# A change to a kernel

A Trainium2 kernel in raw Bass. Each change is traced through the code before it is run; then its result is given, and at the end why.

## The inputs

From the reference program:

~~~python
D_MODEL = 1024
BATCH = 1
SEQ = 256
DEPTH = 1
CHUNK = 64
N_LEFT_CHUNKS = 8
BAND = (N_LEFT_CHUNKS + 1) * CHUNK
ATT_HEADS = 8
HEAD_DIM = 64
ATT_WIDTH = ATT_HEADS * HEAD_DIM
MAX_REL = 128
SGU_BLOCK = 128
SGU_GROUPS = 8
SGU_WIDTH = 512
SGU_GROUP_DIM = SGU_WIDTH // SGU_GROUPS
IN_WIDTH = 3 * ATT_WIDTH + 2 * SGU_WIDTH
N_BRANCHES = 2
N_EXPERTS = 32
TOP_K = 4
D_EXPERT = D_MODEL
SWIGLU_LIMIT = 7.0
SWIGLU_ALPHA = 1.702
EXPERT_BLOCK = 256
N_MOD = 6
EPS = 1e-6
kernel_name = "hybrid_chunk_attn_gmlp_moe_block"
_drawn_inputs = setup_inputs
def setup_inputs(seed: int = 0) -> dict:
    key = jax.random.key(seed)
    ks = jax.random.split(key, 26)
    L, D = DEPTH, D_MODEL
    def nrm(k, shape, scale):
        return jax.random.normal(k, shape, jnp.float32) * scale
    return {
        "x": nrm(ks[0], (BATCH, SEQ, D), 1.0),
        "c": nrm(ks[1], (BATCH, D), 1.0),
        "w_ada": nrm(ks[2], (L, D, N_MOD * D), D ** -0.5),
        "b_ada": nrm(ks[3], (L, N_MOD * D), 0.02),
        "g_pre_mix": 1.0 + nrm(ks[4], (L, D), 0.05),
        "g_post_mix": 1.0 + nrm(ks[5], (L, D), 0.05),
        "w_in": nrm(ks[6], (L, D, IN_WIDTH), D ** -0.5),
        "rel_bias": nrm(ks[7], (L, ATT_HEADS, 2 * MAX_REL + 1), 0.5),
        "sgu_ln_g": 1.0 + nrm(ks[8], (L, SGU_WIDTH), 0.05),
        "sgu_ln_b": nrm(ks[9], (L, SGU_WIDTH), 0.02),
        "w_spatial": nrm(ks[10], (L, SGU_GROUPS, SGU_BLOCK, SGU_BLOCK), 0.5 * SGU_BLOCK ** -0.5),
        "b_spatial": 1.0 + nrm(ks[11], (L, SGU_GROUPS, SGU_BLOCK), 0.1),
        "w_branch_a": nrm(ks[12], (L, ATT_WIDTH, D), ATT_WIDTH ** -0.5),
        "w_branch_b": nrm(ks[13], (L, SGU_WIDTH, D), SGU_WIDTH ** -0.5),
        "w_gate": nrm(ks[14], (L, D, N_BRANCHES * D), D ** -0.5),
        "b_gate": nrm(ks[15], (L, N_BRANCHES * D), 0.02),
        "w_out": nrm(ks[16], (L, D, D), D ** -0.5),
        "g_pre_ffn": 1.0 + nrm(ks[17], (L, D), 0.05),
        "g_post_ffn": 1.0 + nrm(ks[18], (L, D), 0.05),
        "w_router": nrm(ks[19], (L, D, N_EXPERTS), D ** -0.5),
        "b_router": nrm(ks[20], (L, N_EXPERTS), 0.01),
        "w_gate_up": nrm(ks[21], (L, N_EXPERTS, D, 2 * D_EXPERT), D ** -0.5),
        "b_gate_up": nrm(ks[22], (L, N_EXPERTS, 2 * D_EXPERT), 0.02),
        "w_down": nrm(ks[23], (L, N_EXPERTS, D_EXPERT, D), D_EXPERT ** -0.5),
        "b_down": nrm(ks[24], (L, N_EXPERTS, D), 0.02),
    }
def setup_inputs(seed=0):
    import zlib
    import numpy as np
    out = dict(_drawn_inputs(seed))
    spreads = {}
    factors = {'b_gate': 4.127, 'b_gate_up': 6.096, 'b_down': 8.0, 'sgu_ln_g': 3.2, 'sgu_ln_b': 3.494}
    for name, (base, spread) in spreads.items():
        noise = np.random.default_rng([zlib.crc32(name.encode()), seed]).standard_normal(out[name].shape)
        drawn = base * np.exp(spread * noise) if base else spread * noise
        out[name] = __import__('jax').numpy.asarray(drawn.astype(out[name].dtype))
    for name, factor in factors.items():
        out[name] = (out[name] * factor).astype(out[name].dtype)
    return out
~~~

## The kernel

This version passes the check below. Parts that the changes do not touch are left out, as marked.

~~~python
from contextlib import ExitStack
import concourse.bass as bass
from concourse import mybir
ALU = mybir.AluOpType
ACT = mybir.ActivationFunctionType
F32 = mybir.dt.float32
I32 = mybir.dt.int32
BF16 = mybir.dt.bfloat16
AX = mybir.AxisListType
P = 128
TOK, D = 256, 1024
TT = TOK // P
KD = D // P
AW = 512
KA = AW // P
HEADS, HD = 8, 64
NREL = 257
GROUPS = 8
NMOD = 6
NEXP, TOPK = 32, 4
# ... lines 21 to 26 left out
LIMIT, ALPHA, EPS = 7.0, 1.702, 1e-6
# ... lines 28 to 30 left out
BW = 3 * P
# ... lines 32 to 42 stand in the diff
RUN = (NEXP - FIXED) // 4
# ... lines 44 to 46 left out
def page_of(name, part=0, half=0):
    return [n for n, pg in enumerate(PAGES) if pg[1:] == (name, part, half)][0]
def consumed(n):
# ... lines 50 to 61 stand in the diff
    with ExitStack() as ctx:
# ... lines 63 to 66 left out
        def sem(name):
            return ctx.enter_context(nc.semaphore(name))
        arena = sb("arena", [P, 11 * PAGE])
        def page(n, cols=PAGE):
            return arena[:, n * PAGE:n * PAGE + cols]
# ... lines 72 to 78 stand in the diff
        qT = part(at6, KA * TOK).rearrange("p (m t) -> p m t", m=KA)
        kT = part(at6 + 1024, KA * TOK).rearrange("p (m t) -> p m t", m=KA)
        v_sb = part(at6 + 2048, TT * AW).rearrange("p (t w) -> p t w", t=TT)
# ... lines 82 to 85 left out
        bias = part(at7, HEADS * TOK).rearrange("p (h k) -> p h k", h=HEADS)
        ybT = part(at7 + 2048, KA * TOK).rearrange("p (m t) -> p m t", m=KA)
        bsb = part(at7 + 3072, KA * P).rearrange("p (m t) -> p m t", m=KA)
        at8 = 8 * PAGE
        x_sb = part(at8, TT * D).rearrange("p (t d) -> p t d", t=TT)
        hT = part(at8 + 2048, KD * TOK).rearrange("p (k t) -> p k t", k=KD)
        mergedT = hT
        gates = part(at8 + 4096, 2 * KD * TOK).rearrange("p (m t) -> p m t", m=2 * KD)
        shift = part(at8 + 8192, D)
        scale = part(at8 + 9216, D)
        gain1 = part(at8 + 10240, D)
# ... lines 97 to 110 stand in the diff
        iota = sb("iota", [P, TOK])
        rank = sb("rank", [P, TT, NEXP])
        gate_tab = sb("gate_tab", [P, TT, NEXP])
# ... lines 114 to 119 stand in the diff
        pick = sb("pick", [96 + NBR, NBR, TB])
        work = sb("work", [P, 3200])
        prob = work[:, 0:2 * BW].rearrange("p (b k) -> p b k", b=2)
# ... lines 123 to 125 left out
        wr = work[:, 2176:2176 + KD * NEXP].rearrange("p (k e) -> p k e", k=KD)
        before = work[:, 2432:2432 + P]
        wr_shift = work[:, 2560:2560 + KD * NEXP].rearrange("p (k e) -> p k e", k=KD)
        scale_col = work[:, 2816:2816 + KD]
        shift_col = work[:, 2824:2824 + KD]
        squares = [work[:, 1664:2176], work[:, 2688:3200]]
        brow = work[0:HEADS, 0:BW]
# ... lines 133 to 146 left out
        small = sb("small", [P, 352])
        c_act = small[:, 0:8]
# ... lines 149 to 154 left out
        rstd = small[:, 60:68]
# ... lines 156 to 158 left out
        nmax = small[:, 88:92].rearrange("p (b s) -> p b s", b=2)
        psm = small[:, 92:96].rearrange("p (b s) -> p b s", b=2)
# ... lines 161 to 166 stand in the diff
        r1 = small[:, 344:352]
        wr_shift_sum = small[:, 296:328]
        expert_rank = small[0:NEXP, 136:137]
        UP, TOKS, TURN = (0, 1), 2, 3
        pp = psum("pp", [P, 4, 512])
        po = psum("po", [P, 4, 512])
        bias_rows = nc.dram_tensor("bias_rows", [HEADS, BW], F32)
# ... lines 174 to 181 stand in the diff
        s_gain = [sem(f"s_gain{i}") for i in range(4)]
        s_gspill, s_places, s_gback = sem("s_gspill"), sem("s_places"), sem("s_gback")
        s_const, s_pool, s_flip = sem("s_const"), sem("s_pool"), sem("s_flip")
# ... lines 185 to 191 stand in the diff
        s_score, s_soft, s_exp, s_prob = sem("s_score"), sem("s_soft"), sem("s_exp"), sem("s_prob")
        s_pT, s_pTev, s_pv, s_ya = sem("s_pT"), sem("s_pTev"), sem("s_pv"), sem("s_ya")
        s_br, s_mg, s_merged = sem("s_br"), sem("s_mg"), sem("s_merged")
        s_wo0 = sem("s_wo0")
        s_wo, s_sqh, s_ug = sem("s_wo"), sem("s_sqh"), sem("s_ug")
        s_x1, s_sqx, s_h2 = sem("s_x1"), sem("s_sqx"), sem("s_h2")
        s_hm, s_hr, s_r2, s_part, s_rms = sem("s_hm"), sem("s_hr"), sem("s_r2"), sem("s_part"), sem("s_rms")
        s_wr2, s_rconst = sem("s_wr2"), sem("s_rconst")
# ... lines 200 to 240 left out
        def page_k(n, k):
            cols = D if PAGES[n][1] in ("ada", "wo", "ba", "bb") else AW
            return page(n % RING)[:, k * cols:(k + 1) * cols]
        def page_landed(eng, n):
# ... lines 245 to 275 stand in the diff
                    sp.dma_start(bgu[bias_rows_of(slot, hh), :, :], bgu_v[e]).then_inc(s_bgu[slot], 16)
# ... lines 277 to 279 left out
            for n in range(len(PAGES)):
# ... lines 281 to 288 left out
                                     b_down[0][:, j * 512:(j + 1) * 512]).then_inc(s_bd, 16)
# ... lines 290 to 295 stand in the diff
                sp.dma_start(dlo_w[slot].rearrange("p (g r) d -> p g (r d)", r=2),
# ... lines 297 to 360 left out
        def _(pool):
# ... lines 362 to 377 left out
            for group in range(4):
                pool.wait_ge(s_const, 3 + group)
                rows = bias_rows_of(group // 2, group % 2)
                g.tensor_copy(pick[rows, :, :], ident[rows, rows].rearrange("r (i a) -> r i a", a=1).to_broadcast(
                    [NBR, NBR, TB])).then_inc(s_const, 1)
            pool.wait_ge(s_brow, 16)
            g.tensor_copy(brow[:, 0:P - 1], brow[:, P - 1:P].to_broadcast([HEADS, P - 1])).then_inc(s_bfill, 1)
            pool.wait_ge(s_bfill, 1)
            pool.dma_start(bias_rows[:, :], brow).then_inc(s_brows, 16)
# ... lines 387 to 407 stand in the diff
                                ALU.add).then_inc(s_merged, 1)
            pool.wait_ge(s_gspill, 16)
            g.memset(grids, -1.0).then_inc(s_pool, 1)
            pool.wait_ge(s_pool, 5)
            g.iota(key_add, pattern=[[-1, NEXP]], base=NEXP - 1, channel_multiplier=0,
                   allow_small_or_imprecise_dtypes=True).then_inc(s_pool, 1)
# ... lines 414 to 422 left out
            for t in range(TT):
                for half in range(2):
                    cols = slice(half * 512, half * 512 + 512)
                    pool.wait_ge(s_x1, 2 * t + half + 1)
                    g.tensor_tensor(h_sb[:, t, cols], x_sb[:, t, cols], scale[:, cols], ALU.mult).then_inc(s_hm, 1)
                for half in range(2):
                    cols = slice(half * 512, half * 512 + 512)
                    pool.wait_ge(s_hr, 2 * t + half + 1)
                    g.tensor_tensor(h_sb[:, t, cols], h_sb[:, t, cols], shift[:, cols], ALU.add).then_inc(s_h2, 1)
# ... lines 432 to 447 stand in the diff
                act.wait_ge(s_proj, bank + 1)
                a.activation(dst, pp[:, bank % 4, :], func, **kw).then_inc(s_projev, 1)
                bank += 1
# ... lines 451 to 463 stand in the diff
                evac(wsT[:, 4 * b:4 * b + 4, :].rearrange("p g t -> p (g t)"), ACT.Copy)
            for b in range(2):
# ... lines 466 to 484 stand in the diff
                act.wait_ge(s_soft, h + 1)
                a.activation(prob[:, h % 2, 0:P], prob[:, h % 2, 0:P], ACT.Exp, bias=nmax[:, h % 2, 0:1],
                             accum_out=psm[:, h % 2, 0:1])
                a.activation(prob[:, h % 2, P:BW], prob[:, h % 2, P:BW], ACT.Exp, bias=nmax[:, h % 2, 1:2],
# ... lines 489 to 494 stand in the diff
                        act.wait_ge(s_proj, bank + 1)
                    ins = a.activation(gates[:, m, :], pp[:, bank % 4, i * TOK:(i + 1) * TOK], ACT.Sigmoid,
                                       bias=bg_col[:, m:m + 1])
                ins.then_inc(s_projev, 1)
# ... lines 499 to 594 left out
        def _(dve):
            v = nc.vector
            chain = 0
            def link(ins):
                nonlocal chain
                chain += 1
# ... lines 601 to 664 stand in the diff
            dve.wait_ge(s_lnsq, 1)
            link(v.reciprocal(rstd[:, 2:4], rms[:, 2:4]))
            for t in range(TT):
                v.tensor_scalar(vv[:, t, :], vv[:, t, :], meanvar[:, t, 0:1], rstd[:, 2 + t:3 + t],
                                ALU.subtract, ALU.mult).then_inc(s_lnn, 1)
# ... lines 670 to 679 left out
            def normalise(h):
# ... lines 681 to 683 left out
                v.tensor_scalar(prob[:, h % 2, P:BW], prob[:, h % 2, P:BW], prc[:, h % 2, 1:2], None,
                                ALU.mult).then_inc(s_prob, 1)
            def heads_out(m):
# ... lines 687 to 701 stand in the diff
                dst = prob[:, 1, 0:TOK]
                link(v.tensor_tensor(dst.rearrange("p (b t) -> p b t", b=TT), src,
                                     bsb[:, m:m + 1, :].to_broadcast([P, TT, P]), ALU.add))
                v.tensor_tensor(ybT[:, m, :], ybT[:, m, :], dst, ALU.mult).then_inc(s_yb, 1)
                dve.wait_ge(s_yb, m + 1)
            for h in range(HEADS):
                if h + 1 < HEADS:
                    scores_bias(h + 1)
# ... lines 710 to 716 stand in the diff
                dve.wait_ge(s_br, m + 1)
                v.tensor_tensor(gates[:, m, :], pp[:, m % 4, 0:TOK], gates[:, m, :], ALU.mult)
                v.tensor_tensor(gates[:, KD + m, :], pp[:, m % 4, TOK:2 * TOK], gates[:, KD + m, :],
                                ALU.mult).then_inc(s_mg, 1)
            def weigh(t, half):
                cols = slice(half * 512, half * 512 + 512)
                dve.wait_ge(s_sqh, 2 * t + half + 1)
                v.tensor_tensor(h_sb[:, t, cols], po[:, 2 * t + half, :], gain1[:, cols], ALU.mult).then_inc(s_ug, 1)
            def first_part(t, which, first, signal):
                dve.wait_ge(signal, 2 * t + 1)
                v.tensor_scalar(part_ms[:, 2 * which + t:2 * which + t + 1], ssq[:, first + 2 * t:first + 1 + 2 * t], EPS,
                                None, ALU.add).then_inc(s_part, 1)
# ... lines 729 to 747 left out
            def choose(t):
# ... lines 749 to 752 left out
                v.tensor_scalar(r1[:, t:t + 1], top8[:, t, 0:1], -1.0, None, ALU.mult).then_inc(s_ngm, 1)
                link(v.memset(top8[:, t, TOPK:8], FILLER))
# ... lines 755 to 761 stand in the diff
            weigh(0, 1)
# ... lines 763 to 867 left out
            for t in range(TT):
# ... lines 869 to 871 left out
                for half in range(2):
                    cols = slice(half * 512, half * 512 + 512)
                    v.scalar_tensor_tensor(out=y_out[:, t, cols], in0=y_out[:, t, cols], scalar=rstd[:, t:t + 1],
                                           in1=x1_back[:, t, cols], op0=ALU.mult, op1=ALU.add).then_inc(s_yo, 1)
        @block.tensor
# ... lines 877 to 901 stand in the diff
                if bank >= 4:
# ... lines 903 to 924 stand in the diff
                for b in range(2):
                    ps = next_bank()
# ... lines 927 to 932 stand in the diff
            def page_rows(name):
                pg = page_of(name)
                page_landed(pe, pg)
                for t in range(TT):
                    ps = next_bank()
                    for k in range(KD):
                        mm = t_.matmul(ps, hT[:, k, t * P:(t + 1) * P], page_k(pg, k), start=(k == 0),
                                       stop=(k == KD - 1))
                    mm.then_inc(s_proj, 1)
            page_T("q")
            pe.wait_ge(s_ws, 16)
            for b in range(2):
                ps = next_bank()
# ... lines 946 to 972 stand in the diff
                            g = 2 * m + r
                            col = (m % 2) * TOK + b * P
# ... lines 975 to 977 left out
                        mm.then_inc(s_sgu, 1)
# ... lines 979 to 986 stand in the diff
                t_.matmul(po[:, h % 2, P:BW], qT[r:r + HD, m, P:TOK], kT[r:r + HD, m, :], start=True,
# ... lines 988 to 990 left out
            def gate_group(n):
                pg = page_of("gate", n // 2)
# ... lines 993 to 1001 left out
            def branch(m, name, src):
                if m >= 4:
                    pe.wait_ge(s_mg, m - 3)
                else:
                    pe.wait_ge(s_projev, bank - 3 + m)
                page_landed(pe, page_of(name))
                half = ("ba", "bb").index(name)
                for k in range(KA):
                    mm = t_.matmul(pp[:, m % 4, half * TOK:(half + 1) * TOK],
                                   page_k(page_of(name), k)[:, m * P:(m + 1) * P], src[:, k, :], start=(k == 0),
                                   stop=(k == KA - 1))
                return mm
            def values(h):
# ... lines 1015 to 1017 left out
                r, col = HD * (h % 2), 0
# ... lines 1019 to 1022 left out
                                   probT[:, (1 + b) * P:(2 + b) * P], start=(b == 0), stop=(b == 1))
                mm.then_inc(s_pv, 1)
# ... lines 1025 to 1030 stand in the diff
                    branch(0, "bb", ybT)
                    branch(1, "bb", ybT)
# ... lines 1033 to 1042 left out
            branch(2, "bb", ybT)
# ... lines 1044 to 1049 stand in the diff
                branch(m, "ba", yaT).then_inc(s_br, 1)
# ... lines 1051 to 1066 left out
            def route(t):
                for k in range(KD):
                    if k % 4 == 0:
                        pe.wait_ge(s_x1T, 2 * t + k // 4 + 1)
# ... lines 1071 to 1076 stand in the diff
                    mm = wo_part(0, half, k)
            mm.then_inc(s_wo, 1)
# ... lines 1079 to 1244 left out
~~~

## The check

Each version is built for the chip and then run in the instruction-level simulator with its race detector on. The run must end, and the outputs must be finite and agree with the reference within bounds. A version can fail by a data race, a semaphore race, a deadlock, NaN or inf, wrong values, a read of memory that it has not written, or a refusal by the build. The simulator fills memory that was never written with NaN and refuses most reads of bytes that still belong to an earlier tile.

## Change 1, to the kernel above

~~~diff
--- before.py
+++ after.py
@@ -32,11 +32,11 @@
 PAGE = 4096
 PAIR = 2 * P
 RING = 5
-PAGES = [("dve", "ada", 0, 0), ("dve", "ada", 0, 1), ("dve", "ada", 1, 0), ("dve", "ada", 1, 1)]
-PAGES += [("pe", "q", 0, 0)]
-for _n, _name in enumerate(("k", "v", "vv", "u")):
-    PAGES += [("pe", _name, 0, 0), ("dve", "ada", _n + 2, 0), ("dve", "ada", _n + 2, 1)]
-PAGES += [("pe", "gate", _n, 0) for _n in range(4)]
+PAGES = [("dve", "ada", 0, 0), ("col", "ada", 0, 1), ("dve", "ada", 1, 0), ("col", "ada", 1, 1)]
+PAGES += [("pe", "q", 0, 0), ("pe", "k", 0, 0), ("dve", "ada", 2, 0), ("pe", "v", 0, 0), ("dve", "ada", 2, 1)]
+PAGES += [("pe", "vv", 0, 0), ("dve", "ada", 3, 0), ("pe", "u", 0, 0), ("dve", "ada", 3, 1)]
+for _n in range(4):
+    PAGES += [("pe", "gate", _n, 0), ("dve", "ada", 4 + _n // 2, _n % 2)]
 PAGES += [("pe", "ba", 0, 0), ("pe", "bb", 0, 0), ("pe", "wo", 0, 0), ("pe", "wo", 1, 0)]
 IN_COL = {"q": 0, "k": AW, "v": 2 * AW, "u": 3 * AW, "vv": 4 * AW}
 FIXED = 4
@@ -50,12 +50,14 @@
     who, name, i, _ = PAGES[n]
     if who == "dve":
         return "dve_page", sum(1 for pg in PAGES[:n + 1] if pg[0] == "dve")
+    if who == "col":
+        return "col_page", sum(1 for pg in PAGES[:n + 1] if pg[0] == "col")
     if name in ("ba", "bb"):
         return "branch", KD
     if name == "wo":
         return "wo", TT + 1
-    turns = {"q": 0, "gate": 2 + 4}.get(name, 2)
-    return "proj", 8 + 2 * sum(1 for pg in PAGES[:n + 1] if pg[0] == "pe") + turns
+    turns = {"q": 0, "gate": 3 + i // 3}.get(name, 2)
+    return "proj", 4 + 2 * sum(1 for pg in PAGES[:n + 1] if pg[0] == "pe") + turns
 def block_program(nc, x, c, w_ada, b_ada, g_pre_mix, g_post_mix, w_in, rel_rev, sgu_ln_g, sgu_ln_b,
                   w_spatial, b_spatial, w_branch_a, w_branch_b, w_gate, b_gate, w_out, g_pre_ffn,
                   g_post_ffn, w_router, b_router, w_gate_up, b_gate_up, w_down, b_down, out):
@@ -72,7 +74,7 @@
         def part(start, cols):
             return arena[:, start:start + cols]
         at5 = 5 * PAGE
-        acc = part(at5, 2 * D).rearrange("p (b d) -> p b d", b=2)
+        x_hat = part(at5, TT * D).rearrange("p (t d) -> p t d", t=TT)
         vv = part(at5 + 2048, TT * AW).rearrange("p (t w) -> p t w", t=TT)
         ws = part(at5 + 3072, GROUPS * P).rearrange("p (g s) -> p g s", g=GROUPS)
         at6 = 6 * PAGE
@@ -97,14 +99,15 @@
         yaT = part(at8 + 11264, KA * TOK).rearrange("p (m t) -> p m t", m=KA)
         x1T = part(at8 + 11264, KD * P).rearrange("p (k t) -> p k t", k=KD)
         x_squares = part(at8 + 6144, D)
-        bm = part(at8 + 4096, D)[0:NMOD, :]
-        cb_rows = part(at8 + 5120, P)[0:KD + 2 * KD, :]
+        cb_rows = part(at8 + 5120, P)[0:5 * KD, :]
+        mod_rows = part(at8 + 5248, P)[0:2 * KD, :]
         gu_w = [part(b * 4 * PAGE, 4 * PAGE).rearrange("p (k s f) -> p k s f", k=KD, s=2) for b in range(2)]
         dlo_w = [page(9 - b).rearrange("p (k d) -> p k d", k=4) for b in range(2)]
         dhi_w = page(10).rearrange("p (k d) -> p k d", k=4)
         x1_back = page(0, TT * D).rearrange("p (t d) -> p t d", t=TT)
         y_out = page(1, TT * D).rearrange("p (t d) -> p t d", t=TT)
         h_sb = sb("h_sb", [P, TT, D])
+        acc = h_sb
         gain2 = sb("gain2", [P, D])
         ident = sb("ident", [P, P])
         ones = sb("ones", [P, P])
@@ -114,6 +117,7 @@
         tabs = sb("tabs", [NEXP, 3, NEXP], I32)
         nblk_i, wide_i, expert_i = tabs[:, 0, :], tabs[:, 1, :], tabs[:, 2, :]
         bgu = sb("bgu", [96 + NBR, 2, BR])
+        bm = [bgu[32 * h:32 * h + NMOD, :, :].rearrange("p s f -> p (s f)") for h in range(2)]
         grids = gain2[0:NEXP, 0:16 * NEXP].rearrange("p (n e) -> p n e", e=NEXP)
         key_add, place_rank, key, key_T, larger, at_place, at_place_T = [grids[:, n, :] for n in range(7)]
         values, picked, picked_cols = grids[:, 7:10, :], grids[:, 10:13, :], grids[:, 13:16, :]
@@ -161,6 +165,10 @@
         prc = small[:, 96:100].rearrange("p (b s) -> p b s", b=2)
         eps_col = small[:, 100:101]
         b_rt = small[:, 104:136]
+        mix_gain = small[:, 136:144]
+        ffn_gain = small[:, 144:152]
+        mix_scale = small[:, 152:160]
+        mix_shift = small[:, 160:168]
         logit = small[:, 136:208].rearrange("p (t e) -> p t e", t=TT)
         top8 = small[:, 208:224].rearrange("p (t e) -> p t e", t=TT)
         untaken = small[:, 224:296].rearrange("p (t e) -> p t e", t=TT)
@@ -174,8 +182,9 @@
         gain2_dram = nc.dram_tensor("gain2_dram", [1, D], F32)
         x1_dram = nc.dram_tensor("x1_dram", [P, TT, D], F32)
         s_page = [sem(f"s_page{i}") for i in range(RING)]
-        s_dve_page = sem("s_dve_page")
+        s_dve_page, s_col_page, s_split = sem("s_dve_page"), sem("s_col_page"), sem("s_split")
         s_x, s_c, s_ws, s_bm = sem("s_x"), sem("s_c"), sem("s_ws"), sem("s_bm")
+        s_modrows = sem("s_modrows")
         s_ln, s_bs, s_wr = sem("s_ln"), sem("s_bs"), sem("s_wr")
         s_brow, s_bfill, s_brows, s_bias, s_bmask = (sem("s_brow"), sem("s_bfill"), sem("s_brows"),
                                                      sem("s_bias"), sem("s_bmask"))
@@ -185,7 +194,8 @@
         s_cT, s_csig, s_cact = sem("s_cT"), sem("s_csig"), sem("s_cact")
         s_adasum, s_mod_a, s_mod_v = sem("s_adasum"), sem("s_mod_a"), sem("s_mod_v")
         s_wsm = sem("s_wsm")
-        s_ssx, s_scale, s_h = sem("s_ssx"), sem("s_scale"), sem("s_h")
+        s_ssx, s_xhat, s_xT = sem("s_ssx"), sem("s_xhat"), sem("s_xT")
+        s_mixcol, s_hTa, s_hTv = sem("s_mixcol"), sem("s_hTa"), sem("s_hTv")
         s_proj, s_projev = sem("s_proj"), sem("s_projev")
         s_mv, s_lnsq, s_lnn, s_lng, s_lnd = sem("s_mv"), sem("s_lnsq"), sem("s_lnn"), sem("s_lng"), sem("s_lnd")
         s_sgu, s_yb = sem("s_sgu"), sem("s_yb")
@@ -245,31 +255,30 @@
             eng.wait_ge(s_page[n % RING], 16 * (n // RING + 1))
         def page_free(eng, n):
             signal, count = consumed(n)
-            eng.wait_ge({"dve_page": s_dve_page, "branch": s_br, "wo": s_wo, "proj": s_proj}[signal], count)
+            eng.wait_ge({"dve_page": s_dve_page, "col_page": s_col_page, "branch": s_br, "wo": s_wo, "proj": s_proj}[signal], count)
+        def xT_bank(k):
+            return po[:, k // 2, (k % 2) * TOK:(k % 2 + 1) * TOK]
         block = ctx.enter_context(nc.Block())
         @block.sync
         def _(sp):
             def small_loads(n):
                 if n == 0:
-                    sp.dma_start(brow[:, P - 1:BW], rel_rev[0]).then_inc(s_brow, 16)
-                    sp.dma_start(cb_rows[0:KD, :], c.rearrange("a (k p) -> (a k) p", p=P)).then_inc(s_c, 16)
-                    sp.dma_start(cb_rows[KD:3 * KD, :], b_gate.rearrange("a (k p) -> (a k) p", p=P)).then_inc(s_c, 16)
-                    sp.dma_start(bm, b_ada.rearrange("a (n d) -> (a n) d", d=D)).then_inc(s_bm, 16)
-                if n == 4:
                     sp.dma_start(x_sb, x_v).then_inc(s_x, 16)
-                    sp.dma_start(scale, g_pre_mix[0:1, :].to_broadcast([P, D])).then_inc(s_gain[0], 16)
                 if n == 6:
                     sp.dma_start(ws, w_spatial[0].rearrange("g t s -> t g s")).then_inc(s_ws, 16)
+                if n == 8:
                     sp.dma_start(gain1, g_post_mix[0:1, :].to_broadcast([P, D])).then_inc(s_gain[1], 16)
-                if n == 8:
-                    sp.dma_start(gain2[:], g_post_ffn[0:1, :].to_broadcast([P, D])).then_inc(s_gain[3], 16)
+                if n == 10:
                     sp.dma_start(ln_g, sgu_ln_g[0:1, :].to_broadcast([P, AW])).then_inc(s_ln, 16)
                     sp.dma_start(ln_b, sgu_ln_b[0:1, :].to_broadcast([P, AW])).then_inc(s_ln, 16)
-                    sp.dma_start(wr, w_router[0].rearrange("(k p) e -> p k e", p=P)).then_inc(s_wr, 16)
-                    sp.dma_start(b_rt, b_router[0:1, :].to_broadcast([P, NEXP])).then_inc(s_wr, 16)
                     for r in range(2):
                         sp.dma_start(bsb[HD * r:HD * r + HD, :, :],
                                      bs_v[r:r + 1].to_broadcast([HD, KA, P])).then_inc(s_bs, 16)
+                if n == 14:
+                    sp.dma_start(scale, g_pre_ffn[0:1, :].to_broadcast([P, D])).then_inc(s_gain[2], 16)
+                    sp.dma_start(gain2[:], g_post_ffn[0:1, :].to_broadcast([P, D])).then_inc(s_gain[3], 16)
+                    sp.dma_start(wr, w_router[0].rearrange("(k p) e -> p k e", p=P)).then_inc(s_wr, 16)
+                    sp.dma_start(b_rt, b_router[0:1, :].to_broadcast([P, NEXP])).then_inc(s_wr, 16)
             bs_v = b_spatial[0].rearrange("(m r) t -> r m t", r=2)
             def load_bgu(slot, e):
                 for hh in range(2):
@@ -290,6 +299,12 @@
                 if n >= RING:
                     page_free(sp, n - RING)
                 src = page_src(n)
+                if n == 3:
+                    sp.dma_start(page(n)[:, 0:2 * D].rearrange("p (k n) -> p k n", k=2),
+                                 src[:, 0:2, :]).then_inc(s_split, 16)
+                    sp.dma_start(page(n)[:, 2 * D:4 * D].rearrange("p (k n) -> p k n", k=2),
+                                 src[:, 2:4, :]).then_inc(s_page[n], 16)
+                    continue
                 sp.dma_start(page(n % RING).rearrange("p (k n) -> p k n", k=src.shape[1]),
                              src).then_inc(s_page[n % RING], 16)
             def load_dlo(slot, e):
@@ -387,21 +402,19 @@
             pool.wait_ge(s_brows, 16)
             window = bass.AP(bias_rows, 0, [[1, P], [BW, HEADS], [1, TOK]])
             pool.dma_start(bias_up, window).then_inc(s_bias, 16)
-            pool.wait_ge(s_h, TT)
-            pool.dma_start(scale, g_pre_ffn[0:1, :].to_broadcast([P, D])).then_inc(s_gain[2], 16)
-            pool.wait_ge(s_projev, 12)
+            pool.wait_ge(s_projev, 8)
             g.affine_select(out=wsT, in_=wsT, compare_op=ALU.is_ge, fill=0.0, base=0,
                             pattern=[[0, GROUPS], [1, P]], channel_multiplier=-1).then_inc(s_wsm, 1)
             pool.wait_ge(s_projev, 4)
             g.memset(bias[0:HD, :, TOK - HD:TOK], NEG).then_inc(s_bmask, 1)
-            pool.wait_ge(s_mod_v, 3)
-            pool.dma_start(gain2_dram[:, :], gain2[0:1, :]).then_inc(s_gspill, 16)
             for t in range(TT):
                 pool.wait_ge(s_lnn, t + 1)
                 pool.wait_ge(s_ln, 32)
                 g.tensor_tensor(vv[:, t, :], vv[:, t, :], ln_g, ALU.mult).then_inc(s_lng, 1)
                 pool.wait_ge(s_lng, t + 1)
                 g.tensor_tensor(vv[:, t, :], vv[:, t, :], ln_b, ALU.add).then_inc(s_lnd, 1)
+            pool.wait_ge(s_mod_v, 3)
+            pool.dma_start(gain2_dram[:, :], gain2[0:1, :]).then_inc(s_gspill, 16)
             for m in range(KD):
                 pool.wait_ge(s_mg, m + 1)
                 g.tensor_tensor(mergedT[:, m, :], gates[:, m, :], gates[:, KD + m, :],
@@ -432,16 +445,22 @@
         @block.scalar
         def _(act):
             a = nc.scalar
+            for n, rows in enumerate((c, b_gate[:, 0:D], b_gate[:, D:2 * D], g_pre_mix, g_pre_ffn)):
+                act.dma_start(cb_rows[n * KD:(n + 1) * KD, :],
+                              rows.rearrange("a (k p) -> (a k) p", p=P)).then_inc(s_c, 16)
+            act.dma_start(brow[:, P - 1:BW], rel_rev[0]).then_inc(s_brow, 16)
+            act.dma_start(mod_rows, b_ada[:, 0:2 * D].rearrange("a (k p) -> (a k) p", p=P)).then_inc(s_modrows, 16)
+            for half in range(2):
+                act.dma_start(bm[half], b_ada.rearrange("a (n h d) -> h (a n) d", h=2, d=512)[half]).then_inc(s_bm, 16)
             act.wait_ge(s_cact, 1)
             a.activation(c_sig, c_col, ACT.Sigmoid).then_inc(s_csig, 1)
+            a.preload_act_table(ACT.Sqrt)
             act.wait_ge(s_x, 16)
             for t in range(TT):
                 a.activation(x_squares, x_sb[:, t, :], ACT.Square, accum_out=ssq[:, t:t + 1]).then_inc(s_act, 1)
                 act.wait_ge(s_act, t + 1)
             act.wait_ge(s_pool, 3)
             a.activation(rms[:, 0:2], ssq[:, 0:2], ACT.Sqrt, scale=1.0 / D, bias=eps_col).then_inc(s_ssx, 1)
-            act.wait_ge(s_adasum, 1)
-            a.copy(shift, po[:, 2:4, :].rearrange("p b n -> p (b n)")).then_inc(s_mod_a, 1)
             bank = 0
             def evac(dst, func, n_banks=1, **kw):
                 nonlocal bank
@@ -451,13 +470,12 @@
             def heads(buf, b):
                 return buf[:, 2 * b:2 * b + 2, :].rearrange("p m t -> p (m t)")
             for b in range(4):
+                if b == 3:
+                    act.wait_ge(s_mixcol, 1)
+                    for k in range(KD // 2):
+                        a.activation(hT[:, k, :], xT_bank(k), ACT.Identity, scale=mix_scale[:, k:k + 1],
+                                     bias=mix_shift[:, k:k + 1]).then_inc(s_hTa, 1)
                 evac(bias[:, 2 * b:2 * b + 2, :].rearrange("p h k -> p (h k)"), ACT.Copy)
-            for t in range(TT):
-                for q in range(2):
-                    act.wait_ge(s_proj, bank + 1)
-                    a.copy(hT[:, 4 * q:4 * q + 4, t * P:(t + 1) * P],
-                           pp[:, bank % 4, :].rearrange("p (k t) -> p k t", k=4)).then_inc(s_projev, 1)
-                    bank += 1
             for b in range(2):
                 evac(heads(qT, b), ACT.Copy, scale=float(HD) ** -0.5)
             for b in range(2):
@@ -466,19 +484,18 @@
                 evac(heads(kT, b), ACT.Copy)
             for t in range(TT):
                 evac(v_sb[:, t, :], ACT.Copy)
-            act.wait_ge(s_adasum, 4)
-            act.wait_ge(s_h, TT)
-            a.copy(shift, po[:, 0:2, :].rearrange("p b n -> p (b n)")).then_inc(s_mod_a, 1)
+            def evac_col(col):
+                nonlocal bank
+                act.wait_ge(s_proj, bank + 1)
+                a.copy(col, pp[:, bank % 4, 0:KD]).then_inc(s_projev, 1)
+                bank += 1
             for t in range(TT):
                 evac(vv[:, t, :], ACT.Gelu)
             for b in range(2):
                 evac(heads(ybT, b), ACT.Gelu)
-            for col in (scale_col, shift_col):
-                for q in range(2):
-                    act.wait_ge(s_proj, bank + 1)
-                    a.copy(col[:, 4 * q:4 * q + 4],
-                           pp[:, bank % 4, :].rearrange("p (k t) -> p k t", k=4)[:, :, 0]).then_inc(s_projev, 1)
-                    bank += 1
+            evac_col(shift_col)
+            act.wait_ge(s_adasum, 4)
+            a.copy(shift, po[:, 0:2, :].rearrange("p b n -> p (b n)")).then_inc(s_mod_a, 1)
             act.wait_ge(s_mv, TT)
             a.activation(rms[:, 2:4], meanvar[:, :, 1], ACT.Sqrt, bias=eps_col).then_inc(s_lnsq, 1)
             def softmax_exp(h):
@@ -489,6 +506,8 @@
                              accum_out=psm[:, h % 2, 1:2]).then_inc(s_exp, 1)
             softmax_exp(0)
             for h in range(HEADS):
+                if h == 6:
+                    evac_col(scale_col)
                 for i in range(2):
                     m = 2 * h + i
                     if i == 0:
@@ -601,64 +620,64 @@
                 ins.then_inc(s_dve, 1)
                 dve.wait_ge(s_dve, chain)
             dve.wait_ge(s_cT, 1)
+            v.tensor_copy(mix_gain, pp[:, 0, 3 * KD:4 * KD])
+            v.tensor_copy(ffn_gain, pp[:, 0, 4 * KD:5 * KD])
             v.tensor_copy(cb_col, pp[:, 0, 0:3 * KD]).then_inc(s_cact, 1)
             dve.wait_ge(s_csig, 1)
             v.tensor_tensor(c_act, c_col, c_sig, ALU.mult).then_inc(s_cact, 1)
             dve.wait_ge(s_cact, 2)
-            dve.wait_ge(s_bm, 16)
+            def page_sum(n, half, ks):
+                pg = page_of("ada", n, half)
+                page_landed(dve, pg)
+                for k in ks:
+                    kk = 4 * half + k
+                    if kk == 0:
+                        link(v.tensor_scalar(acc[:, n % 2, :], page_k(pg, k), c_act[:, kk:kk + 1], None, ALU.mult))
+                        for h in range(2 if n >= 2 else 0):
+                            rows, cols = slice(32 * h, 32 * h + NMOD), slice(512 * h, 512 * h + 512)
+                            ins = v.scalar_tensor_tensor(out=acc[rows, n % 2, cols], in0=bm[h],
+                                                         scalar=ident[rows, 32 * h + n:32 * h + n + 1],
+                                                         in1=acc[rows, n % 2, cols], op0=ALU.mult, op1=ALU.add)
+                        if n >= 2:
+                            link(ins)
+                        continue
+                    ins = v.scalar_tensor_tensor(out=acc[:, n % 2, :], in0=page_k(pg, k), scalar=c_act[:, kk:kk + 1],
+                                                 in1=acc[:, n % 2, :], op0=ALU.mult, op1=ALU.add)
+                    if k < 3:
+                        link(ins)
+                    else:
+                        ins.then_inc(s_dve_page, 1)
+                        dve.wait_ge(s_dve_page, consumed(pg)[1])
             def modulation(n):
-                if n >= 2:
-                    dve.wait_ge(s_adasum, n - 1)
+                dve.wait_ge(s_bm, 32)
+                dve.wait_ge(s_adasum, n - 1)
                 for half in range(2):
-                    pg = page_of("ada", n, half)
-                    page_landed(dve, pg)
-                    for k in range(4):
-                        kk = 4 * half + k
-                        if kk == 0:
-                            link(v.tensor_scalar(acc[:, n % 2, :], page_k(pg, k), c_act[:, kk:kk + 1], None, ALU.mult))
-                            link(v.scalar_tensor_tensor(out=acc[0:NMOD, n % 2, :], in0=bm, scalar=ident[0:NMOD, n:n + 1],
-                                                        in1=acc[0:NMOD, n % 2, :], op0=ALU.mult, op1=ALU.add))
-                            continue
-                        ins = v.scalar_tensor_tensor(out=acc[:, n % 2, :], in0=page_k(pg, k), scalar=c_act[:, kk:kk + 1],
-                                                     in1=acc[:, n % 2, :], op0=ALU.mult, op1=ALU.add)
-                        if k < 3:
-                            link(ins)
-                        else:
-                            ins.then_inc(s_dve_page, 1)
-                            dve.wait_ge(s_dve_page, 2 * n + half + 1)
+                    page_sum(n, half, range(4))
             def mod_bank(n):
                 return po[:, 2:4, :] if n % 2 == 0 else po[:, 0:2, :]
             def flat2(ap):
                 return ap.rearrange("p b n -> p (b n)")
-            modulation(0)
-            modulation(1)
             dve.wait_ge(s_ssx, 1)
             link(v.reciprocal(rstd[:, 0:2], rms[:, 0:2]))
-            dve.wait_ge(s_adasum, 2)
-            dve.wait_ge(s_gain[0], 16)
-            v.scalar_tensor_tensor(out=scale, in0=flat2(mod_bank(1)), scalar=1.0, in1=scale,
-                                   op0=ALU.add, op1=ALU.mult).then_inc(s_scale, 1)
-            dve.wait_ge(s_scale, 1)
-            dve.wait_ge(s_mod_a, 1)
-            for t in range(TT):
-                link(v.scalar_tensor_tensor(out=h_sb[:, t, :], in0=x_sb[:, t, :], scalar=rstd[:, t:t + 1], in1=scale,
-                                            op0=ALU.mult, op1=ALU.mult))
-                v.tensor_tensor(h_sb[:, t, :], h_sb[:, t, :], shift, ALU.add).then_inc(s_h, 1)
+            for t in range(TT):
+                v.tensor_scalar(x_hat[:, t, :], x_sb[:, t, :], rstd[:, t:t + 1], None, ALU.mult).then_inc(s_xhat, 1)
+            page_sum(0, 0, range(4))
+            page_sum(1, 0, range(4))
+            dve.wait_ge(s_col_page, 2)
+            v.scalar_tensor_tensor(out=mix_scale, in0=pp[:, 3, KD:2 * KD], scalar=1.0, in1=mix_gain,
+                                   op0=ALU.add, op1=ALU.mult)
+            v.tensor_copy(mix_shift, pp[:, 3, 0:KD]).then_inc(s_mixcol, 1)
+            dve.wait_ge(s_mixcol, 1)
+            dve.wait_ge(s_xT, 1)
+            for k in range(KD // 2, KD):
+                v.tensor_scalar(hT[:, k, :], xT_bank(k), mix_scale[:, k:k + 1], mix_shift[:, k:k + 1],
+                                ALU.mult, ALU.add).then_inc(s_hTv, 1)
             modulation(2)
             dve.wait_ge(s_adasum, 3)
             dve.wait_ge(s_gain[1], 16)
             v.tensor_tensor(gain1, gain1, flat2(mod_bank(2)), ALU.mult).then_inc(s_mod_v, 1)
             modulation(3)
-            modulation(4)
-            dve.wait_ge(s_adasum, 5)
-            dve.wait_ge(s_gain[2], 16)
-            v.scalar_tensor_tensor(out=scale, in0=flat2(mod_bank(4)), scalar=1.0, in1=scale,
-                                   op0=ALU.add, op1=ALU.mult).then_inc(s_mod_v, 1)
-            modulation(5)
-            dve.wait_ge(s_adasum, 6)
-            dve.wait_ge(s_gain[3], 16)
-            v.tensor_tensor(gain2[:], gain2[:], flat2(mod_bank(5)), ALU.mult).then_inc(s_mod_v, 1)
-            dve.wait_ge(s_projev, 18)
+            dve.wait_ge(s_projev, 14)
             for t in range(TT):
                 link(v.bn_stats(stats[:, t, :], vv[:, t, :]))
                 v.bn_aggr(meanvar[:, t, :], stats[:, t, :]).then_inc(s_mv, 1)
@@ -687,15 +706,8 @@
                 dve.wait_ge(s_pv, 2 * m + 2)
                 v.tensor_copy(yaT[:, m, :], po[:, 3, 0:TOK]).then_inc(s_ya, 1)
             scores_bias(0)
-            dve.wait_ge(s_wr, 32)
-            dve.wait_ge(s_projev, 24)
-            def over_experts(col):
-                return col.rearrange("p (k a) -> p k a", a=1).to_broadcast([P, KD, NEXP])
-            link(v.tensor_tensor(wr_shift, wr, over_experts(shift_col), ALU.mult))
-            v.tensor_reduce(wr_shift_sum, wr_shift.rearrange("p k e -> p e k"), AX.X, ALU.add)
-            v.tensor_tensor(wr, wr, over_experts(scale_col), ALU.mult).then_inc(s_wr2, 1)
             dve.wait_ge(s_bs, 32)
-            dve.wait_ge(s_projev, 20)
+            dve.wait_ge(s_projev, 16)
             for m in range(KA):
                 dve.wait_ge(s_sgu, m // 2 + 1)
                 src = po[:, 2 + m // 2, (m % 2) * TOK:(m % 2 + 1) * TOK].rearrange("p (b t) -> p b t", b=TT)
@@ -710,7 +722,26 @@
                 normalise(h)
                 if h >= 2 and h % 2 == 0:
                     heads_out(h // 2 - 1)
+                n, half = 4 + h // 4, h // 2 % 2
+                if h % 4 == 0:
+                    dve.wait_ge(s_adasum, n - 1)
+                page_sum(n, half, range(2 * (h % 2), 2 * (h % 2) + 2))
             heads_out(KA - 1)
+            dve.wait_ge(s_wr, 32)
+            dve.wait_ge(s_projev, 24)
+            link(v.scalar_tensor_tensor(out=scale_col, in0=scale_col, scalar=1.0, in1=ffn_gain, op0=ALU.add, op1=ALU.mult))
+            def over_experts(col):
+                return col.rearrange("p (k a) -> p k a", a=1).to_broadcast([P, KD, NEXP])
+            link(v.tensor_tensor(wr_shift, wr, over_experts(shift_col), ALU.mult))
+            v.tensor_reduce(wr_shift_sum, wr_shift.rearrange("p k e -> p e k"), AX.X, ALU.add)
+            v.tensor_tensor(wr, wr, over_experts(scale_col), ALU.mult).then_inc(s_wr2, 1)
+            dve.wait_ge(s_adasum, 5)
+            dve.wait_ge(s_gain[2], 16)
+            v.scalar_tensor_tensor(out=scale, in0=flat2(mod_bank(4)), scalar=1.0, in1=scale,
+                                   op0=ALU.add, op1=ALU.mult).then_inc(s_mod_v, 1)
+            dve.wait_ge(s_adasum, 6)
+            dve.wait_ge(s_gain[3], 16)
+            v.tensor_tensor(gain2[:], gain2[:], flat2(mod_bank(5)), ALU.mult).then_inc(s_mod_v, 1)
             v.memset(y_sb, 0.0).then_inc(s_zero, 1)
             v.memset(selgT, 0.0).then_inc(s_zero, 1)
             for m in range(KD):
@@ -755,7 +786,7 @@
                 link(v.match_replace(untaken[:, t, :], top8[:, t, :], logit[:, t, :], TAKEN))
                 v.tensor_tensor(chosen[:, t, :], untaken[:, t, 0:NEXP], logit[:, t, 0:NEXP],
                                 ALU.not_equal).then_inc(s_chosen, 1)
-            dve.wait_ge(s_mod_a, 2)
+            dve.wait_ge(s_mod_a, 1)
             v.memset(logit[:, :, NEXP:NEXP + 8 - TOPK], FILLER)
             weigh(0, 0)
             first_part(0, 0, 2, s_sqh)
@@ -877,25 +908,8 @@
         def _(pe):
             t_ = nc.tensor
             pe.wait_ge(s_const, 1)
-            pe.wait_ge(s_c, 32)
-            t_.transpose(pp[:, 0, 0:3 * KD], cb_rows, ident[0:3 * KD, 0:3 * KD]).then_inc(s_cT, 1)
-            def modulation_sum(n):
-                if n == 0:
-                    pe.wait_ge(s_pool, 2)
-                elif n == 2:
-                    pe.wait_ge(s_mod_a, 1)
-                elif n == 3:
-                    pe.wait_ge(s_scale, 1)
-                elif n == 4:
-                    pe.wait_ge(s_mod_v, 1)
-                elif n == 5:
-                    pe.wait_ge(s_mod_a, 2)
-                pe.wait_ge(s_dve_page, 2 * n + 2)
-                for half in range(2):
-                    mm = t_.matmul(po[:, 2 * (1 - n % 2) + half, :], ones[:], acc[:, n % 2, half * 512:(half + 1) * 512],
-                                   start=True, stop=True)
-                mm.then_inc(s_adasum, 1)
-            modulation_sum(0)
+            pe.wait_ge(s_c, 80)
+            t_.transpose(pp[:, 0, 0:5 * KD], cb_rows, ident[0:5 * KD, 0:5 * KD]).then_inc(s_cT, 1)
             bank = 0
             def next_bank():
                 nonlocal bank
@@ -903,22 +917,60 @@
                     pe.wait_ge(s_projev, bank - 3)
                 bank += 1
                 return pp[:, (bank - 1) % 4, :]
-            pe.wait_ge(s_cact, 1)
-            pe.wait_ge(s_flip, 1)
-            pe.wait_ge(s_bias, 16)
-            for b in range(4):
+            def column_sums(n, at, stop=False):
+                for j in range(KD):
+                    mm = t_.matmul(at[:, j:j + 1], acc[:, n % 2, j * P:(j + 1) * P], ones[:, 0:1], start=False,
+                                   stop=stop and j == KD - 1, skip_group_check=True)
+                return mm
+            def column_products(n, ks, stop=False):
+                pg = page_of("ada", n, 1)
+                for k in ks:
+                    for j in range(KD):
+                        mm = t_.matmul(pp[:, 3, n * KD + j:n * KD + j + 1], page_k(pg, k)[:, j * P:(j + 1) * P],
+                                       c_act[:, 4 + k:5 + k], start=False,
+                                       stop=stop and (k, j) == (3, KD - 1), skip_group_check=True)
+                return mm
+            def flip_heads(b):
+                pe.wait_ge(s_flip, 1)
+                pe.wait_ge(s_bias, 16)
                 t_.matmul(next_bank(), flip, bias_up[:, 2 * b:2 * b + 2, :].rearrange("p h k -> p (h k)"), start=True,
                           stop=True).then_inc(s_proj, 1)
-            modulation_sum(1)
-            for t in range(TT):
-                pe.wait_ge(s_h, t + 1)
-                for q in range(2):
-                    ps = next_bank()
-                    for i in range(4):
-                        mm = t_.transpose(ps[:, i * P:(i + 1) * P], h_sb[:, t, (4 * q + i) * P:(4 * q + i + 1) * P],
-                                          ident[:])
-                    mm.then_inc(s_proj, 1)
-            pe.wait_ge(s_projev, 8)
+            pe.wait_ge(s_modrows, 16)
+            t_.matmul(pp[:, 3, 0:2 * KD], mod_rows, ident[0:2 * KD, 0:2 * KD], start=True, stop=False,
+                      skip_group_check=True)
+            for t in range(TT):
+                pe.wait_ge(s_xhat, t + 1)
+                for k in range(KD):
+                    mm = t_.transpose(xT_bank(k)[:, t * P:(t + 1) * P], x_hat[:, t, k * P:(k + 1) * P], ident[:])
+            mm.then_inc(s_xT, 1)
+            pe.wait_ge(s_pool, 2)
+            pe.wait_ge(s_cact, 2)
+            page_landed(pe, page_of("ada", 0, 1))
+            column_products(0, range(4)).then_inc(s_col_page, 1)
+            pe.wait_ge(s_dve_page, 1)
+            column_sums(0, pp[:, 3, 0:KD]).then_inc(s_adasum, 1)
+            for b in range(3):
+                flip_heads(b)
+            pe.wait_ge(s_split, 16)
+            column_products(1, range(2))
+            pe.wait_ge(s_dve_page, 2)
+            column_sums(1, pp[:, 3, KD:2 * KD]).then_inc(s_adasum, 1)
+            page_landed(pe, page_of("ada", 1, 1))
+            column_products(1, range(2, 4), stop=True).then_inc(s_col_page, 1)
+            pe.wait_ge(s_mixcol, 1)
+            flip_heads(3)
+            def modulation_sum(n):
+                pe.wait_ge(s_dve_page, 2 * n)
+                for half in range(2):
+                    mm = t_.matmul(po[:, 2 * (1 - n % 2) + half, :], ones[:], acc[:, n % 2, half * 512:(half + 1) * 512],
+                                   start=True, stop=True)
+                mm.then_inc(s_adasum, 1)
+            def modulation_column(n):
+                pe.wait_ge(s_dve_page, 2 * n)
+                ps = next_bank()
+                for j in range(KD):
+                    mm = t_.matmul(ps[:, j:j + 1], acc[:, n % 2, j * P:(j + 1) * P], ones[:, 0:1], start=True, stop=True)
+                mm.then_inc(s_proj, 1)
             def page_T(name):
                 pg = page_of(name)
                 page_landed(pe, pg)
@@ -927,6 +979,8 @@
                     for i in range(2):
                         m = 2 * b + i
                         for k in range(KD):
+                            if name == "q" and m == 0:
+                                pe.wait_ge(s_hTa if k < KD // 2 else s_hTv, k % (KD // 2) + 1)
                             mm = t_.matmul(ps[:, i * TOK:(i + 1) * TOK], page_k(pg, k)[:, m * P:(m + 1) * P],
                                            hT[:, k, :], start=(k == 0), stop=(k == KD - 1))
                     mm.then_inc(s_proj, 1)
@@ -946,27 +1000,17 @@
                 for i in range(4):
                     mm = t_.transpose(ps[:, i * P:(i + 1) * P], ws[:, 4 * b + i, :], ident[:])
                 mm.then_inc(s_proj, 1)
-            modulation_sum(2)
             page_T("k")
             page_rows("v")
+            modulation_sum(2)
+            page_rows("vv")
+            page_T("u")
+            modulation_column(3)
             modulation_sum(3)
-            page_rows("vv")
-            modulation_sum(4)
-            page_T("u")
-            modulation_sum(5)
-            pe.wait_ge(s_mod_v, 2)
-            pe.wait_ge(s_mod_a, 2)
-            for rows in (scale, shift):
-                for q in range(2):
-                    ps = next_bank()
-                    for i in range(4):
-                        mm = t_.transpose(ps[:, i * P:(i + 1) * P], rows[:, (4 * q + i) * P:(4 * q + i + 1) * P],
-                                          ident[:])
-                    mm.then_inc(s_proj, 1)
             def spatial():
                 pe.wait_ge(s_lnd, TT)
                 pe.wait_ge(s_wsm, 1)
-                pe.wait_ge(s_mod_v, 2)
+                pe.wait_ge(s_mod_v, 1)
                 for m in range(KA):
                     for r in range(2):
                         for b in range(TT):
@@ -979,8 +1023,8 @@
             def scores(h):
                 m, r = h // 2, HD * (h % 2)
                 if h == 0:
-                    pe.wait_ge(s_projev, 14)
-                    pe.wait_ge(s_mod_v, 3)
+                    pe.wait_ge(s_projev, 10)
+                    pe.wait_ge(s_mod_a, 1)
                 if h >= 2:
                     pe.wait_ge(s_soft, h - 1)
                 t_.matmul(po[:, h % 2, 0:P], qT[r:r + HD, m, 0:P], kT[r:r + HD, m, 0:P], start=True, stop=True)
@@ -1025,6 +1069,8 @@
             gate_group(0)
             spatial()
             for h in range(HEADS):
+                if h == 5:
+                    modulation_column(4)
                 if h + 1 < HEADS:
                     gate_group(h + 1)
                 else:
@@ -1044,6 +1090,9 @@
             values(HEADS - 1)
             branch(3, "bb", ybT)
             pe.wait_ge(s_ya, KA)
+            modulation_sum(4)
+            pe.wait_ge(s_soft, HEADS)
+            modulation_sum(5)
             for m in range(KD):
                 if m >= 4:
                     branch(m, "bb", ybT)
@@ -1071,6 +1120,7 @@
                     mm = t_.matmul(pp[:, 2 + t, 0:NEXP], x1T[:, k, :], wr[:, k, :], start=(k == 0),
                                    stop=(k == KD - 1), skip_group_check=True)
                 mm.then_inc(s_lg, 1)
+            pe.wait_ge(s_mod_v, 3)
             for k in range(KD):
                 pe.wait_ge(s_merged, k + 1)
                 for half in range(2):
~~~

### Trace

1. The hunks, in the diff's order.
   - `PAGES`: ada 0/1 second halves become "col" pages; the ada 3 to 5 pages move later. There are still 25 pages.
   - `consumed`: a "col" case and new proj constants.
   - Arena: `x_hat` replaces `acc`; `acc = h_sb`; `bm` moves into `bgu`; `cb_rows` grows to 40 rows; `mod_rows` is new.
   - `small`: four [P, 8] columns at 136 to 168.
   - Semaphores: `s_col_page`, `s_split`, `s_modrows`, `s_xhat`, `s_xT`, `s_mixcol`, `s_hTa`, `s_hTv`.
   - SP: loads are regrouped and page 3 is split. Pool: waits move, and the `scale` load leaves.
   - ACT: early DMAs, half of `hT`, `evac_col`. The eight-step `hT` evacuation and four column evacuations leave.
   - DVE: `page_sum`, `mix_scale`, half of `hT`, ada 4 and 5 spread over the heads.
   - PE: column products in `pp` bank 3, `x_hat` transposes in `po`, `modulation_column`; twelve `next_bank` turns leave and two arrive.

2. Do the proj release counts agree with `s_proj`? Flips give 4, q 6, ws 8, k 10, v 12, vv 14, u 16, column 3 17. Gate groups 0 to 5 give 18 to 23, column 4 (before group 6, at `h == 5`) 24, groups 6 and 7 give 25 and 26. The formula gives q 4+2=6, k 4+4+2=10, u 4+10+2=16, gate0 4+12+3=19, gate2 4+16+3=23, gate3 4+18+4=26. All agree.

3. Do the dve and col counts agree? The dve pages are 0, 2, 6, 8, 10, 12, 14, 16, 18, 20, so counts run 1 to 10. `modulation_sum(n)` waits 2n, which is 4, 6, 8 and 10. Column products end with `s_col_page` 1 and 2. Agreed.

4. Does accumulation in `pp` bank 3 hold? One `start=True` matmul writes columns 0:16, and every later one there has `start=False`. Flips 0 to 2 use banks 0 to 2, and `flip_heads(3)` comes after `pe.wait_ge(s_mixcol, 1)`. The Trainium skill's PSUM page says a first matmul clears the bits of the whole bank and later ones add where the bit is set; no second start falls in between. Bank 0's `cT` is read by DVE before `s_cact` 2, which PE awaits before the flips. Closed.

5. Does ACT read `xT_bank` without waiting on `s_xT`? It waits `s_mixcol`, which DVE raises after `s_col_page` 2, which PE raises on a matmul behind the transposes. PE matmuls complete in program order, so this is ordered. ACT takes `po` banks 0 and 1 (k 0 to 3), DVE banks 2 and 3. `page_T("q")` waits both `s_hTa` and `s_hTv` up to 4 before `modulation_sum` rewrites `po`.

6. `acc` in `h_sb`: n=2 waits `s_adasum` 1, n=3 waits 2, n=4 waits 3, n=5 waits 4. Each is the sum of n-2, and the column reads sit ahead of those sums on PE. `weigh` writes `h_sb` after DVE has waited `s_adasum` 6. Closed.

7. `bm` in `bgu`: its rows are written by the ACT queue and `s_bm` 32 covers both halves. When `load_bgu(0, ...)` first runs is left out, as is the value of `BR`; nothing follows from them here. The four `small` columns lie in `logit`, which is first written after their last read.

8. Late sums: `modulation_sum(4)` writes `po` banks 2 and 3 after `s_ya` 4, `modulation_sum(5)` banks 0 and 1 after `s_soft` 8. Output matmuls wait `s_mod_v` 3, which DVE raises only after it has read both. No cycle: DVE's ada 5 pages need pages 13 and 15 released, hence gate groups 1 and 3 only.

9. ACT's turns: flips 4, q 6, ws 8, k 10, v 12, vv 14, u 16, `shift_col` 17, gates up to 23, `scale_col` 24 (at `h == 6`), gates 25 and 26. DVE's waits of 14, 16 and 24 and Pool's 8 and 4 fit.

10. Who else depends on the bank total? `branch` has `pe.wait_ge(s_projev, bank - 3 + m)` for m below 4, and writes the fixed bank `pp[:, m % 4, ...]`. Before the change the total was 4+4+2+2+2+2+2+2+4+8 = 32, a multiple of 4. So m=0 waited 29, exactly turn 28 in bank 0. Now the total is 26, and 26 % 4 = 2. Is the wait still enough?
    - m=0 writes bank 0. Its last user is turn 24 (gate group 6), whose evacuation makes `s_projev` 25. The wait is 23.
    - m=1 writes bank 1. Its last user is turn 25 (gate group 7), evacuated at 26. The wait is 24.
    - m=2 writes bank 2 (turn 22, needs 23) and waits 25. m=3 writes bank 3 (turn 23, needs 24) and waits 26. These two are safe.

11. Does another edge cover m=0 and m=1? PE issues `branch(0, "bb", ybT)` and `branch(1, "bb", ybT)` in the else arm at h=7, after the h=6 trip. ACT reads bank 1 for gates m=14 and 15 in its own trip h=7, after `softmax_exp(7)` and the head-6 work.
    - Page bb is page 22, which needs page 17 released: `s_proj` 23. That is PE's own count, and says nothing of ACT's turn 25 or 26.
    - Pages 20 and 21 ahead of it need `s_proj` 21 and `s_dve_page` 8, which DVE gives at h=3.
    - PE's h=6 trip ends in lines 1033 to 1042, left out. Since `values(HEADS - 1)` stands after the loop, that trip can at most await probabilities or values of head 6 or earlier. ACT's work for those precedes its trip 7 gates.
    - `next_bank` for group 7 waited only 22.

    So nothing orders ACT's sigmoid read of `pp[:, 1, :]` before PE's write into `pp[:, 1, 256:512]`. For bank 0 a left-out line might help; for bank 1 none of the printed edges does.

12. What follows? PE may write a bank that ACT is still reading. The Trainium skill's PSUM page says two engines on one bank and quadrant at once raise a collision and that nothing arbitrates. Even without overlap in time, the two accesses are unordered.

13. Weighing: counts, accumulation bits and page releases close. The fault met first is the stale assumption in `branch` that the bank total is a multiple of four. It leaves a write-after-read on `pp` bank 1, and by the printed lines bank 0 too, with no ordering edge. Timing could deliver the right numbers, but a race detector that follows semaphores should report it. The forecast is a data race.

Verdict before the run: it fails with a data race (chance of passing: 10 in 100).

### Result

The version failed with a data race.

~~~text
PsumBankConflict: PSUM bank conflict (core 0): PE WRITE(pp) and the earlier Activation READ(pp) both use PSUM bank 0, partitions 0-31, and nothing orders them: the earlier instruction is Activation instruction #71 and engine PE is only synchronized with Activation instructions through #68.
Prior Instruction I-565 : ACT Activation out=[dt.float32@arena_set+40192:[[45056, 128], [1, 256]]] in=[dt.float32@pp_set+256:[[2048, 128], [1, 256]], dt.float32@small_set+37:[[352, 128], [1, 1]], 1, 0] func=ActivationFunctionType.Sigmoid  update:S[s_projev]++1
Current Instruction I-1983 :  PE Matmult wait:S[s_page2]>=80 out=[dt.float32@pp_set+256:[[2048, 128], [1, 256]]] in=[dt.float32@arena_set+30720:[[45056, 128], [1, 256]], dt.float32@arena_set+8192:[[45056, 128], [1, 128]]] start_tensor_calc=True stop_tensor_calc=False tile_size=(128, 128) tile_position=(0, 0) 
~~~

## Trying a fix

Steps 10 and 11 found it. PE's `branch(0, "bb", ybT)`, with `s_page2` at 80, writes `pp` bank 0 after `s_projev` 23. Activation #71 is gate 13's sigmoid, turn 25. Banks 0 to 3 need 25, 26, 23 and 24, so the wait must follow `bank`.

~~~diff
--- before.py
+++ after.py
@@ -1048,5 +1048,5 @@
                     pe.wait_ge(s_mg, m - 3)
                 else:
-                    pe.wait_ge(s_projev, bank - 3 + m)
+                    pe.wait_ge(s_projev, bank - (bank - 1 - m) % 4)
                 page_landed(pe, page_of(name))
                 half = ("ba", "bb").index(name)
~~~

With 26 turns the waits become 25, 26, 23 and 24, the last evacuation of each bank. Waiting for 26 at m=1 also covers all gates before the first `s_br`. The new risk is a deadlock: PE now waits for ACT's trip 7 gates, whose inputs by step 11 likely stop at PE's trip 6. A second hidden conflict, for instance on `bgu`, stays possible. Chance of passing: 71 in 100.

The patched version passed the check.

The run confirms the wait on bank 0, where the first version stopped. Bank 1's gap was never reported, and the patched version was not run on a chip. The patch cures the fault: each wait now names the last evacuation of its fixed bank. PE now holds its early branches for m=0 and m=1 until ACT has evacuated gate groups 6 and 7 respectively. The forecast's account of deadlock leaned on left-out lines, as its "likely" says.

## Why change 1 failed

The deciding rule is the one that the check enforces: two engines that use one PSUM bank in the same 32-partition quadrant need an ordering edge. Before the change, `bank - 3 + m` supplied it only because the turn total, 32, was a multiple of 4, so waits of 29 to 32 fell on banks 0 to 3 in order. The Trainium skill's PSUM page says that a chip does not arbitrate such a collision and that data can be wrong, so the result could be wrong on a chip when the accesses overlap.

The trace in hindsight. Step 10 decided it: the total of 26, the wait of 23 and the need of 25 for m=0 all recount.

Two counts in step 1 are false. "twelve `next_bank` turns leave": eight leave, four for `hT` and four for the columns, and 32 - 8 + 2 = 26, as step 10 uses. "eight-step `hT` evacuation": it has four steps, two `t` by two `q`.

Step 11 left bank 0 open, since "a left-out line might help"; the result shows that none does. Its bank 1 finding rests on the printed edges and on what it infers of the left-out lines 1033 to 1042, and no run tested it alone. Step 7 left the reuse of `bgu` open; the patched version shows nothing failing there in the simulator.

To carry over. When a change alters how many turns a rotating set of PSUM banks takes, recount the total and check each later fixed bank index against the evacuation count its wait really covers.
